# Regrouping the split-weight buffers by chunk parity, and prefetching one expert weight place before the last output projection ends

A Trainium2 kernel in raw Bass, reviewed for correctness before it was run.

## The reference

~~~python
import math
import jax, jax.numpy as jnp
from jax import lax
import numpy as np
D_MODEL = 1024
BATCH = 1
SEQ = 512
DEPTH = 1
CHUNK = 64
Q_BLOCK = 128
EPS = 1e-6
H_A = 4
DH_A = 64
W_A = H_A * 2 * DH_A
H_B = 8
DH_B = 64
W_B = H_B * DH_B
H_I = 4
D_I = 64
TOPK_MAX = 256
N_MEM = 256
H_X = 4
DH_X = D_MODEL // H_X
N_GROUPS = 4
EXP_PER_GROUP = 8
N_EXPERTS = N_GROUPS * EXP_PER_GROUP
TOP_K_INNER = 2
D_EXPERT = 512
MOE_BLOCK = 256
IN_WIDTHS = (H_A * 2 * DH_A, H_A * 2 * DH_A, H_A * 2 * DH_A, H_B * DH_B, DH_B, DH_B, H_I * D_I, D_I, H_I)
D_IN = sum(IN_WIDTHS)
IN_SPLITS = tuple(sum(IN_WIDTHS[:i + 1]) for i in range(len(IN_WIDTHS) - 1))
kernel_name = "hybrid_diff_dsa_hiermoe_block"
def rms_norm(x, g):
    xf = x.astype(jnp.float32)
    y = xf * lax.rsqrt(jnp.mean(xf * xf, axis=-1, keepdims=True) + EPS)
    return (y * g.astype(jnp.float32)).astype(x.dtype)
def alibi_slopes(n):
    return jnp.asarray([2.0 ** (-8.0 * (i + 1) / n) for i in range(n)], dtype=jnp.float32)
def to_blocks(a):
    b, s = a.shape[:2]
    a = a.reshape((b, s // Q_BLOCK, Q_BLOCK) + a.shape[2:])
    return jnp.moveaxis(a, 1, 0)
def from_blocks(o):
    o = jnp.moveaxis(o, 0, 1)
    return o.reshape((o.shape[0], o.shape[1] * o.shape[2]) + o.shape[3:])
def chunk_allowed(t, s):
    return (t[:, None] // CHUNK) >= (s[None, :] // CHUNK)
def diff_attention(q, k, v, lam, slopes):
    s_len = q.shape[1]
    pos = jnp.arange(s_len, dtype=jnp.int32)
    scale = DH_A ** -0.5
    def one_block(args):
        q_blk, t = args
        sc = jnp.einsum('bqhmd,bshmd->bhmqs', q_blk, k).astype(jnp.float32) * scale
        dist = jnp.abs(t[:, None] - pos[None, :]).astype(jnp.float32)
        sc = sc - slopes[None, :, None, None, None] * dist
        sc = jnp.where(chunk_allowed(t, pos), sc, -jnp.inf)
        p = jax.nn.softmax(sc, axis=-1)
        a = p[:, :, 0] - lam * p[:, :, 1]
        return jnp.einsum('bhqs,bshe->bqhe', a.astype(v.dtype), v)
    o = lax.map(one_block, (to_blocks(q), pos.reshape(-1, Q_BLOCK)))
    return from_blocks(o)
def dsa_attention(q, k, v, q_idx, k_idx, w_idx, slopes, k_sel):
    s_len = q.shape[1]
    pos = jnp.arange(s_len, dtype=jnp.int32)
    scale = DH_B ** -0.5
    gather = jax.vmap(lambda arr, ii: arr[ii])
    def one_block(args):
        q_blk, qi_blk, wi_blk, t = args
        dots = jnp.einsum('bqhd,bsd->bqhs', qi_blk, k_idx).astype(jnp.float32)
        isc = jnp.einsum('bqhs,bqh->bqs', jax.nn.relu(dots), wi_blk.astype(jnp.float32))
        isc = jnp.where(chunk_allowed(t, pos)[None], isc, -jnp.inf)
        top_val, top_idx = lax.top_k(isc, k_sel)
        valid = top_val > -jnp.inf
        k_g = gather(k, top_idx)
        v_g = gather(v, top_idx)
        sc = jnp.einsum('bqhd,bqkd->bhqk', q_blk, k_g).astype(jnp.float32) * scale
        dist = jnp.abs(t[None, :, None] - top_idx).astype(jnp.float32)
        sc = sc - slopes[None, :, None, None] * dist[:, None]
        sc = jnp.where(valid[:, None], sc, -jnp.inf)
        p = jax.nn.softmax(sc, axis=-1)
        return jnp.einsum('bhqk,bqkd->bqhd', p.astype(v.dtype), v_g)
    o = lax.map(one_block, (to_blocks(q), to_blocks(q_idx), to_blocks(w_idx), pos.reshape(-1, Q_BLOCK)))
    return from_blocks(o)
def memory_cross_attention(xn, memn, w_cq, w_ckv, w_co):
    b, s, d = xn.shape
    m = memn.shape[1]
    q = (xn @ w_cq).reshape(b, s, H_X, DH_X)
    k, v = jnp.split((memn @ w_ckv).reshape(m and b, m, 2, H_X, DH_X), 2, axis=2)
    k, v = k[:, :, 0], v[:, :, 0]
    sc = jnp.einsum('bshd,bmhd->bhsm', q, k).astype(jnp.float32) * (DH_X ** -0.5)
    p = jax.nn.softmax(sc, axis=-1)
    o = jnp.einsum('bhsm,bmhd->bshd', p.astype(v.dtype), v).reshape(b, s, d)
    return o @ w_co
def hier_moe(x2, w_group, b_group, w_router, b_router, w1, w3, w2):
    n, d = x2.shape
    g_logits = (x2 @ w_group).astype(jnp.float32) + b_group.astype(jnp.float32)
    p_group = jax.nn.softmax(g_logits, axis=-1)
    g_idx = jnp.argmax(g_logits, axis=-1).astype(jnp.int32)
    p_g = jnp.take_along_axis(p_group, g_idx[:, None], axis=1)[:, 0]
    e_logits = ((x2 @ w_router).astype(jnp.float32) + b_router.astype(jnp.float32)).reshape(n, N_GROUPS, EXP_PER_GROUP)
    e_in = jnp.take_along_axis(e_logits, g_idx[:, None, None], axis=1)[:, 0]
    top_p, top_i = lax.top_k(jax.nn.softmax(e_in, axis=-1), TOP_K_INNER)
    gate = p_g[:, None] * top_p / jnp.sum(top_p, axis=-1, keepdims=True)
    expert = g_idx[:, None] * EXP_PER_GROUP + top_i.astype(jnp.int32)
    flat_e = expert.reshape(-1)
    n_assign = flat_e.shape[0]
    flat_tok = jnp.repeat(jnp.arange(n, dtype=jnp.int32), TOP_K_INNER)
    flat_gate = gate.reshape(-1)
    order = jnp.argsort(flat_e)
    sorted_e = flat_e[order]
    counts = jnp.bincount(flat_e, length=N_EXPERTS).astype(jnp.int32)
    padded = (counts + MOE_BLOCK - 1) // MOE_BLOCK * MOE_BLOCK
    pad_end = jnp.cumsum(padded)
    pad_start = pad_end - padded
    start = jnp.cumsum(counts) - counts
    rank = jnp.arange(n_assign, dtype=jnp.int32) - start[sorted_e]
    dest = pad_start[sorted_e] + rank
    n_blocks = -(-n_assign // MOE_BLOCK) + N_EXPERTS
    n_slots = n_blocks * MOE_BLOCK
    slot_tok = jnp.full((n_slots,), n, dtype=jnp.int32).at[dest].set(flat_tok[order])
    slot_gate = jnp.zeros((n_slots,), jnp.float32).at[dest].set(flat_gate[order])
    block_expert = jnp.minimum(
        jnp.searchsorted(pad_end, jnp.arange(n_blocks, dtype=jnp.int32) * MOE_BLOCK, side='right'),
        N_EXPERTS - 1).astype(jnp.int32)
    x_pad = jnp.concatenate([x2, jnp.zeros((1, d), x2.dtype)], axis=0)
    def expert_block(args):
        tok, gte, e = args
        xb = x_pad[tok]
        hb = jax.nn.silu(xb @ w1[e]) * (xb @ w3[e])
        return (hb @ w2[e]) * gte[:, None].astype(x2.dtype)
    y_slots = lax.map(expert_block, (slot_tok.reshape(n_blocks, MOE_BLOCK),
                                     slot_gate.reshape(n_blocks, MOE_BLOCK), block_expert))
    y = jnp.zeros((n + 1, d), x2.dtype).at[slot_tok].add(y_slots.reshape(n_slots, d))
    return y[:n]
def setup_inputs(seed: int = 0) -> dict:
    key = jax.random.key(seed)
    ks = jax.random.split(key, 32)
    def nrm(k, shape, scale):
        return jax.random.normal(k, shape, jnp.float32) * scale
    def gain(k, shape):
        return 1.0 + 0.02 * jax.random.normal(k, shape, jnp.float32)
    L, D = DEPTH, D_MODEL
    return {
        "x": nrm(ks[0], (BATCH, SEQ, D), 1.0),
        "mem": nrm(ks[1], (BATCH, N_MEM, D), 1.0),
        "mix_norm": gain(ks[2], (L, D)),
        "w_in": nrm(ks[3], (L, D, D_IN), D ** -0.5),
        "lam_q1": nrm(ks[4], (L, DH_A), 0.1),
        "lam_k1": nrm(ks[5], (L, DH_A), 0.1),
        "lam_q2": nrm(ks[6], (L, DH_A), 0.1),
        "lam_k2": nrm(ks[7], (L, DH_A), 0.1),
        "diff_subln": gain(ks[8], (L, 2 * DH_A)),
        "w_branch_a": nrm(ks[9], (L, W_A, D), W_A ** -0.5),
        "w_branch_b": nrm(ks[10], (L, W_B, D), W_B ** -0.5),
        "w_gate": nrm(ks[11], (L, D, 2 * D), D ** -0.5),
        "b_gate": nrm(ks[12], (L, 2 * D), 0.02),
        "w_out": nrm(ks[13], (L, D, D), D ** -0.5),
        "cross_norm": gain(ks[14], (L, D)),
        "mem_norm": gain(ks[15], (L, D)),
        "w_cq": nrm(ks[16], (L, D, D), D ** -0.5),
        "w_ckv": nrm(ks[17], (L, D, 2 * D), D ** -0.5),
        "w_co": nrm(ks[18], (L, D, D), D ** -0.5),
        "ffn_norm": gain(ks[19], (L, D)),
        "w_group": nrm(ks[20], (L, D, N_GROUPS), D ** -0.5),
        "b_group": nrm(ks[21], (L, N_GROUPS), 0.01),
        "w_router": nrm(ks[22], (L, D, N_EXPERTS), D ** -0.5),
        "b_router": nrm(ks[23], (L, N_EXPERTS), 0.01),
        "w1": nrm(ks[24], (L, N_EXPERTS, D, D_EXPERT), D ** -0.5),
        "w3": nrm(ks[25], (L, N_EXPERTS, D, D_EXPERT), D ** -0.5),
        "w2": nrm(ks[26], (L, N_EXPERTS, D_EXPERT, D), D_EXPERT ** -0.5),
        "final_norm": gain(ks[27], (D,)),
    }
def reference(x, mem, mix_norm, w_in, lam_q1, lam_k1, lam_q2, lam_k2, diff_subln, w_branch_a, w_branch_b,
              w_gate, b_gate, w_out, cross_norm, mem_norm, w_cq, w_ckv, w_co, ffn_norm, w_group, b_group,
              w_router, b_router, w1, w3, w2, final_norm):
    b, s, d = x.shape
    k_sel = min(TOPK_MAX, s // 4)
    slopes_a = alibi_slopes(H_A)
    slopes_b = alibi_slopes(H_B)
    h = x
    for l in range(DEPTH):
        lambda_init = 0.8 - 0.6 * math.exp(-0.3 * l)
        xn = rms_norm(h, mix_norm[l])
        q_a, k_a, v_a, q_b, k_b, v_b, q_i, k_i, w_i = jnp.split(xn @ w_in[l], IN_SPLITS, axis=-1)
        lam = (jnp.exp(jnp.sum(lam_q1[l].astype(jnp.float32) * lam_k1[l].astype(jnp.float32)))
               - jnp.exp(jnp.sum(lam_q2[l].astype(jnp.float32) * lam_k2[l].astype(jnp.float32)))
               + lambda_init)
        y_a = diff_attention(q_a.reshape(b, s, H_A, 2, DH_A), k_a.reshape(b, s, H_A, 2, DH_A),
                             v_a.reshape(b, s, H_A, 2 * DH_A), lam, slopes_a)
        y_a = (rms_norm(y_a, diff_subln[l]) * (1.0 - lambda_init)).reshape(b, s, W_A)
        y_b = dsa_attention(q_b.reshape(b, s, H_B, DH_B), k_b, v_b,
                            q_i.reshape(b, s, H_I, D_I), k_i,
                            w_i * (H_I ** -0.5 * D_I ** -0.5), slopes_b, k_sel).reshape(b, s, W_B)
        gates = jax.nn.sigmoid((xn @ w_gate[l]).astype(jnp.float32) + b_gate[l].astype(jnp.float32)).astype(h.dtype)
        g_a, g_b = jnp.split(gates, 2, axis=-1)
        merged = g_a * (y_a @ w_branch_a[l]) + g_b * (y_b @ w_branch_b[l])
        h = h + merged @ w_out[l]
        h = h + memory_cross_attention(rms_norm(h, cross_norm[l]), rms_norm(mem, mem_norm[l]),
                                       w_cq[l], w_ckv[l], w_co[l])
        y_f = hier_moe(rms_norm(h, ffn_norm[l]).reshape(b * s, d), w_group[l], b_group[l],
                       w_router[l], b_router[l], w1[l], w3[l], w2[l])
        h = h + y_f.reshape(b, s, d)
    return rms_norm(h, final_norm)
_drawn_inputs = setup_inputs
def setup_inputs(seed=0):
    import zlib
    import numpy as np
    out = dict(_drawn_inputs(seed))
    spreads = {}
    factors = {'lam_q2': 2.759,
     'b_gate': 4.429,
     'cross_norm': 6.169,
     'mem_norm': 8.0,
     'b_group': 56.736,
     'b_router': 33.808,
     'final_norm': 9.706,
     'ffn_norm': 8.0}
    for name, (base, spread) in spreads.items():
        noise = np.random.default_rng([zlib.crc32(name.encode()), seed]).standard_normal(out[name].shape)
        drawn = base * np.exp(spread * noise) if base else spread * noise
        out[name] = __import__('jax').numpy.asarray(drawn.astype(out[name].dtype))
    for name, factor in factors.items():
        out[name] = (out[name] * factor).astype(out[name].dtype)
    return out
~~~

## The kernel before

This version passed the check below.

Parts that the change does not touch are left out, as marked.

~~~python
import math
import concourse.bass as bass
from concourse import mybir
EPS = 1e-6
D = 1024
SEQ = 512
P = 128
KT = D // P
TT = SEQ // P
CHUNK = 64
H_A, DH_A = 4, 64
H_B, DH_B = 8, 64
H_I, D_I = 4, 64
K_SEL = min(256, SEQ // 4)
N_MEM = 256
MT = N_MEM // P
H_X = 4
DH_X = D // H_X
NG, EPG = 4, 8
NE = NG * EPG
DE = 512
BLK = 64
TOPK = 2
MAX_OVER = SEQ * TOPK // (BLK + 1) + 1
N_BLOCKS = -(-(NE + MAX_OVER + 1) // 2) * 2
NQ = N_BLOCKS // 2
NOQ = NQ - NE // 2
NONE_AT = 2048
LAMBDA_INIT = 0.8 - 0.6 * math.exp(-0.3 * 0)
BIG = 1e30
TAKEN = -3e38
NROUND = K_SEL // 8
C_QA, C_KA, C_VA = 0, 512, 1024
C_QB, C_KB, C_VB = 1536, 2048, 2112
C_QI, C_KI, C_WI = 2176, 2432, 2496
def build(nc, x, mem, mix_norm, w_in, lam_q1, lam_k1, lam_q2, lam_k2, diff_subln, w_branch_a, w_branch_b,
          w_gate, b_gate, w_out, cross_norm, mem_norm, w_cq, w_ckv, w_co, ffn_norm, w_group, b_group,
          w_router, b_router, w1, w3, w2, final_norm, out):
    f32, f32r, bf16, i32 = mybir.dt.float32, mybir.dt.float32r, mybir.dt.bfloat16, mybir.dt.int32
    ACT, ALU, AX = mybir.ActivationFunctionType, mybir.AluOpType, mybir.AxisListType
    sbuf_at = [-(-nc.sbuf_base // 32) * 32]
    def region(nbytes):
        start = sbuf_at[0]
        sbuf_at[0] += -(-nbytes // 32) * 32
        return start
    def at(name, shape, dtype, start, offset=0):
        return nc.alloc_sbuf_tensor_at(name, shape, dtype, offset=start + offset)
    KB = 1024
    R_RAW = region(48 * KB)
    R_W = region(32 * KB)
    R_A = region(32 * KB)
    R_B = region(32 * KB)
    R_C = region(41 * KB)
    R_H = region(16 * KB)
    R_S = region(8 * KB - 1200)
    WORK1, DIST, ZERO = R_S, R_S + KB, R_S + 3 * KB
    small_at = [4 * KB]
    WCH = 2048
    raw = [at(f"raw{s}", [P, WCH], f32, R_RAW, 8 * KB * s) for s in range(3)]
    whi = [at(f"whi{s}", [P, WCH], f32r, R_W, 8 * KB * s) for s in range(2)]
    wlo = [at(f"wlo{s}", [P, WCH], f32r, R_W, 16 * KB + 8 * KB * s) for s in range(2)]
    E_SLOTS = [R_A, R_RAW + 32 * KB, R_B, R_RAW, R_RAW + 16 * KB, R_W, R_W + 16 * KB, R_B + 16 * KB, R_A + 16 * KB]
    NS = len(E_SLOTS)
    eraw = [at(f"eraw{s}", [P, 2 * WCH], f32, a) for s, a in enumerate(E_SLOTS)]
    xT_hi = at("xT_hi", [P, KT, SEQ], f32r, R_A)
    xT_lo = at("xT_lo", [P, KT, SEQ], f32r, R_A, 16 * KB)
    mg_hi = at("mg_hi", [P, KT, SEQ], f32r, R_A)
    mg_lo = at("mg_lo", [P, KT, SEQ], f32r, R_A, 16 * KB)
    cT_hi = at("cT_hi", [P, KT, SEQ], f32r, R_A)
    cT_lo = at("cT_lo", [P, KT, SEQ], f32r, R_A, 16 * KB)
    xf = at("xf", [P, TT, D], f32, R_A, 16 * KB)
    gates = at("gates", [P, 2 * KT, SEQ], f32, R_B)
    junk_raw = at("junk_raw", [P, D], f32, R_RAW, 44 * KB)
    junk_c = at("junk_c", [P, D], f32, R_C, 36 * KB)
    hn = at("hn", [P, TT, D], f32, R_B)
    qcT = at("qcT", [P, KT, SEQ], f32, R_B)
    oT_lo = at("oT_lo", [P, KT, SEQ], f32r, R_B, 16 * KB)
    vbwi = at("vbwi", [DH_B + H_I, SEQ], f32, R_B)
    qaT = at("qaT", [P, H_A, SEQ], f32, R_C)
    kaT = at("kaT", [P, H_A, SEQ], f32, R_C, 8 * KB)
    va = at("va", [P, TT, 512], f32, R_C, 16 * KB)
    qbT = at("qbT", [P, 4, SEQ], f32, R_C, 24 * KB)
    kbT = at("kbT", [P, SEQ], f32, R_C, 32 * KB)
    kiT = at("kiT", [P, SEQ], f32, R_C, 34 * KB)
    qiT = at("qiT", [P, 2, SEQ], f32, R_C, 36 * KB)
    vb = at("vb", [P, TT, DH_B], f32, R_C, 40 * KB)
    yaT_hi = at("yaT_hi", [P, 4, SEQ], f32r, R_C)
    yaT_lo = at("yaT_lo", [P, 4, SEQ], f32r, R_C, 8 * KB)
    ybT_hi = at("ybT_hi", [P, 4, SEQ], f32r, R_C, 16 * KB)
    ybT_lo = at("ybT_lo", [P, 4, SEQ], f32r, R_H, 8 * KB)
    mrow = at("mrow", [P, MT, D], f32, R_C)
    kcT = at("kcT", [P, KT, N_MEM], f32, R_C, 8 * KB)
    mT_hi = at("mT_hi", [P, KT, N_MEM], f32r, R_C, 16 * KB)
    mT_lo = at("mT_lo", [P, KT, N_MEM], f32r, R_C, 24 * KB)
    vc = at("vc", [P, MT, D], f32, R_C, 32 * KB)
    oT_hi = at("oT_hi", [P, KT, SEQ], f32r, R_C, 16 * KB)
    fT = at("fT", [P, KT, SEQ], f32, R_C, 16 * KB)
    gain_o = at("gain_o", [P, D], f32, R_C, 4 * KB)
    RT = 1988
    rt = at("rt", [P, RT], f32, R_C, 8 * KB)
    NW = 64
    wr = at("wr", [P, KT, NW], f32, R_C, 32 * KB)
    log_part = at("log_part", [P, SEQ], f32, R_C)
    both_rows = at("both_rows", [P, NG + NE], f32, R_C, 2 * KB)
    tri = at("tri", [P, P], bf16, R_C, 40 * KB)
    ones = at("ones", [P, P], bf16, R_C, 40 * KB + 256)
    M_bf = at("M_bf", [P, TT, NE], bf16, R_C, 40 * KB + 512)
    xrow = at("xrow", [P, TT, D], f32, R_H)
    ya = at("ya", [P, TT, 512], f32, R_H)
    h = at("h", [P, TT, D], f32, R_H)
    blk = at("blk", [P, D], f32, R_C, 16 * KB)
    XT = [at(f"XT{b}", [P, KT, P], f32, R_C, (24, 8)[b] * KB) for b in (0, 1)]
    sg = at("sg", [P, DE], f32, R_C, 20 * KB)
    Hs = at("Hs", [P, DE], f32, R_C, 22 * KB)
    HT = at("HT", [P, 4, P], f32, R_C, 28 * KB)
    gg = at("gg", [P, DE], f32, R_C, 30 * KB)
    Yh = at("Yh", [P, D], f32r, R_C)
    Yl = at("Yl", [P, D], f32r, R_C, 32 * KB)
    S = at("S", [P, SEQ], f32r, R_C, 39 * KB)
    diag = at("diag", [P, TOPK * TT, P], f32, R_C)
    slot_row = at("slot_row", [P, TOPK, SEQ], f32, R_C, 12 * KB)
    junk_t = at("junk_t", [P, D], f32, R_C, 8 * KB)
    sg_o = at("sg_o", [P, 4, BLK], f32, R_C, 20 * KB)
    gg_o = at("gg_o", [P, 4, BLK], f32, R_C, 21 * KB)
    XTo = at("XTo", [P, KT, BLK], f32, R_C, 24 * KB)
    HTo = at("HTo", [P, 4, BLK], f32, R_C, 24 * KB)
    Gs_o = at("Gs_o", [P, DE], f32, R_C, 26 * KB)
    Yo = at("Yo", [BLK, D], f32, R_C, 28 * KB)
    lane_o = at("lane_o", [P, TOPK * TT, P], bf16, R_C, 8 * KB)
    Us_o = at("Us_o", [P, DE], f32, R_C, 8 * KB)
    S_o = at("S_o", [BLK, SEQ], f32, R_C, 10 * KB)
    tab_o = at("tab_o", [BLK, TOPK, 2 * NOQ], f32, R_C, 22 * KB + 512)
    pick_o = at("pick_o", [BLK, TOPK, 2 * NOQ], f32, R_C, 22 * KB + 704)
    cur_f = at("cur_f", [BLK, 2], f32, R_C, 22 * KB + 896)
    cur_i = at("cur_i", [BLK, 1], i32, R_C, 22 * KB + 928)
    slot_i, low_i = (at(n, [P, TOPK * TT], i32, R_C, 23 * KB + 32 * i) for i, n in enumerate(("slot_i", "low_i")))
    low_f, pair_f = (at(n, [P, TOPK * TT], f32, R_C, 23 * KB + 64 + 32 * i) for i, n in enumerate(("low_f", "pair_f")))
    count_o = at("count_o", [BLK, 1], f32, R_C, 22 * KB + 960)
    c_o = at("c_o", [BLK, 1], f32, R_C, 22 * KB + 992)
    one_lane = at("one_lane", [P, TOPK * TT, P], bf16, R_C, 34 * KB)
    one_pair = at("one_pair", [P, TOPK * TT, NE // 2], f32, R_C, 36 * KB)
    by_p = at("by_p", [P, TOPK * TT, NE // 2], bf16, R_C, 36 * KB + 512)
    by_tile = at("by_tile", [P, TOPK * TT, NE // 2], bf16, R_C, 36 * KB + 768)
    by_gate = [at(f"by_gate{i}", [P, TOPK * TT, NE // 2], bf16, R_C, 37 * KB + 256 * i) for i in range(3)]
    rank_of = at("rank_of", [P, TOPK * TT, NE], f32, R_C, 38 * KB)
    far_pair = at("far_pair", [P, TOPK * TT, NOQ], f32, R_C, 36 * KB)
    far_p, far_tile, *far_gate = [at(f"far{i}", [P, TOPK * TT, NOQ], bf16, R_C, 36 * KB + 512 + 256 * i) for i in range(5)]
    sbuf = [[at(f"s{a}{m}", [P, SEQ], f32, R_RAW, (32, 36, 24)[a] * KB + 2 * KB * m) for m in (0, 1)]
            for a in range(3)]
    pT = [[at(f"pT{a}{m}", [P, TT, P], f32, R_RAW, (40, 28)[a] * KB + 2 * KB * m) for m in (0, 1)]
          for a in (0, 1)]
    cp = at("cp", [P, 2, TT, N_MEM], f32, R_RAW, 32 * KB)
    cpT = at("cpT", [P, MT, SEQ], f32, R_RAW, 40 * KB)
    def small(name, shape, dtype=f32):
        n = 4
# ... lines 156 to 158 left out
        small_at[0] += -(-n // 32) * 32
        assert small_at[0] <= 8 * KB - 1200, small_at
        return t
    work = [None, at("work1", [P, 256], f32, WORK1), at("work2", [P, 384], f32, R_RAW, 44 * KB),
            at("work3", [P, 512], f32, R_RAW, 46 * KB)]
    dist = at("dist", [P, SEQ], f32, DIST)
    ident = small("ident", [P, P])
# ... lines 166 to 174 left out
    nmax = small("nmax", [P, 3, 4])
    ssum = small("ssum", [P, 3, 4])
    rsum = small("rsum", [P, 3, 4])
    top8 = small("top8", [P, 8])
    g12 = small("g12", [P, TOPK, TT])
    slot_f = small("slot_f", [P, TOPK * TT])
    twice = small("twice", [P, TOPK * TT])
    x_at = small("x_at", [P, NE // 2], i32)
    lane_col = small("lane_col", [P, 1])
    pair_slots = small("pair_slots", [P, NE // 2])
    pair_gates = small("pair_gates", [P, NE // 2])
    gate_part = [small(f"gate_part{i}", [P, TOPK * TT], bf16) for i in range(3)]
    gate_rest = small("gate_rest", [P, TOPK * TT])
    lane = small("lane", [P, P])
    lane2 = at("lane2", [P, P], f32, ZERO, 512)
    odd_e = small("odd_e", [P, NE])
    gain_x = small("gain_x", [P, KT])
    pairs = small("pairs", [P, NQ])
    p_col = small("p_col", [P, 1])
    tile_col = small("tile_col", [P, TOPK * TT])
    blocks_o = small("blocks_o", [P, 2 * NOQ])
    over_i = small("over_i", [P, 1 + MAX_OVER], i32)
    crows = at("crows", [49, P], f32, R_RAW, 32 * KB)
    lamr = at("lamr", [P, 4, DH_A], f32, R_RAW, 34 * KB)
    lamp = at("lamp", [P, 2, DH_A], f32, R_RAW, 36 * KB)
    rt_at = [0]
    def rview(*shape):
        n = 1
        for s in shape:
            n *= s
        v = rt[:, rt_at[0]:rt_at[0] + n]
        rt_at[0] += n
        assert rt_at[0] <= RT
        return v if len(shape) == 1 else v.rearrange("p (a b) -> p a b", b=shape[1])
    rview(64)
    r_iota, r_iotam = rview(NE), rview(NE)
    r_log, r_el, r_tmp = rview(TT, NG + NE), rview(TT, NE), rview(TT, NE)
    r_oh2 = rview(TOPK * TT, NE)
    r_oh = [r_oh2[:, 0:TT, :], r_oh2[:, TT:, :]]
    r_gmax, r_m1, r_m2, r_least, r_gsum, r_e2, r_d2 = (rview(TT) for _ in range(7))
    r_goh, r_gdif, r_gexp = rview(TT, NG), rview(TT, NG), rview(TT, NG)
    r_rank = rview(TT + 1, NE)
    r_over, r_one, r_end, r_base, r_first, r_rest = (rview(NE) for _ in range(6))
    r_full = rview(SEQ // BLK - 1, NE)
    r_cmp = rview(MAX_OVER, NE)
    r_list = rview(1 + MAX_OVER)
    xrows = nc.dram_tensor("xrows", (SEQ, D), f32).ap()
    ps = [nc.alloc_psum_tensor(f"ps{b}", [P, 512], f32) for b in range(8)]
    win = w_in[0].rearrange("(k p) n -> p k n", p=P)
    wg = w_gate[0].rearrange("(k p) n -> p k n", p=P)
    wa = w_branch_a[0].rearrange("(k p) n -> p k n", p=P)
    wb = w_branch_b[0].rearrange("(k p) n -> p k n", p=P)
    wo = w_out[0].rearrange("(k p) n -> p k n", p=P)
    wcq = w_cq[0].rearrange("(k p) n -> p k n", p=P)
    wckv = w_ckv[0].rearrange("(k p) n -> p k n", p=P)
    wco = w_co[0].rearrange("(k p) n -> p k n", p=P)
    chunks = []
    def fm_chunk(src, c0):
        chunks.append((256, [(src[:, :, c0:c0 + 256], 0, KT, 0, 256)]))
        return len(chunks) - 1
    def tm_chunks(src, c0):
        for half in (0, 1):
            chunks.append((512, [(src[:, 4 * half:4 * half + 4, c0:c0 + 512], 0, 4, 0, 512)]))
        return len(chunks) - 2
    chunks.append((128, [(win[:, :, c:c + 64], 0, KT, o, 64) for o, c in ((0, C_KB), (64, C_KI))]))
    CH_K = 0
    chunks.append((68, [(win[:, :, C_VB:C_VB + 64], 0, KT, 0, 64), (win[:, :, C_WI:C_WI + 4], 0, KT, 64, 4)]))
    CH_VBWI = 1
    CH_QI = fm_chunk(win, C_QI)
    CH_QA = [fm_chunk(win, C_QA + 256 * j) for j in (0, 1)]
    CH_KA = [fm_chunk(win, C_KA + 256 * j) for j in (0, 1)]
    CH_VA = tm_chunks(win, C_VA)
    CH_QB = [fm_chunk(win, C_QB + 256 * j) for j in (0, 1)]
    CH_G = [fm_chunk(wg, 256 * j) for j in range(8)]
    CH_BR = []
    for j in range(4):
        chunks.append((256, [(wa[:, :, 256 * j:256 * j + 256], 0, 4, 0, 256),
                             (wb[:, :, 256 * j:256 * j + 256], 4, 8, 0, 256)]))
        CH_BR.append(len(chunks) - 1)
    CH_WO = [tm_chunks(wo, 512 * n) for n in (0, 1)]
    CH_CK = [fm_chunk(wckv, 256 * j) for j in range(4)]
    CH_CV = [tm_chunks(wckv, D + 512 * n) for n in (0, 1)]
    CH_CQ = [fm_chunk(wcq, 256 * j) for j in range(4)]
    CH_CO = [tm_chunks(wco, 512 * n) for n in (0, 1)]
    NCH = len(chunks)
    RING = 3
    raw_dmas = [0] * RING
    raw_need = []
    for n, (_, parts) in enumerate(chunks):
        raw_dmas[n % RING] += len(parts)
        raw_need.append(16 * raw_dmas[n % RING])
    def chunk_cols(n):
        ncol, parts = chunks[n]
        return ncol * max(k1 for _, _, k1, _, _ in parts)
    A_UNITS = [("A", qt, hd) for qt in range(TT) for hd in range(H_A)]
    B_UNITS = [("B", qt, pair) for qt in range(TT) for pair in range(H_B // 2)]
    UNITS = A_UNITS + B_UNITS
    steps = [("norm", "x"), ("cols",), ("split", 0)]
    steps += [("xT", k) for k in range(KT)] + [("split", 1)]
    def fm(n, js=(0, 1)):
        for j in js:
            steps.append(("fm", n, j))
        if n + 2 < NCH:
            steps.append(("split", n + 2))
    def tm(n, kind, between=()):
        steps.append(("tm", n, kind, 0))
        steps.append(("split", n + 2))
        steps.extend(between)
        steps.append(("tm", n, kind, 1))
        steps.extend([("tmout", n, kind)])
        if n + 3 < NCH:
            steps.append(("split", n + 3))
    fm(CH_K, (0,))
    steps.append(("vbwi",))
    steps.append(("split", CH_VBWI + 2))
    steps += [("fm", CH_QI, 0), ("vbwiT",), ("fm", CH_QI, 1), ("split", CH_QI + 2), ("lambda",)]
    selecting = [("index", qt, hd) for qt in range(1, TT) for hd in range(H_I)]
    selecting += [("topk", qt, r) for qt in range(1, TT) for r in range(NROUND)]
    def select(n=2):
        steps.extend(selecting[:n])
        del selecting[:n]
    for n in CH_QA + CH_KA:
        for j in (0, 1):
            steps.append(("fm", n, j))
            if j == 1:
                steps.append(("split", n + 2))
            select(4 if selecting[0][:2] != ("topk", 2) else 3)
    steps.append(("tm", CH_VA, "va", 0))
    select(5)
    steps += [("split", CH_VA + 2), ("score", 0), ("score", 1), ("tm", CH_VA, "va", 1)]
    select(5)
    steps += [("tmout", CH_VA, "va"), ("split", CH_VA + 3)]
    steps += [("exp", 0), ("exp", 1), ("score", 2)]
    for n in CH_QB:
        steps.append(("fm", n, 0))
        if n == CH_QB[1]:
            steps.append(("fin", 0))
        select(2)
        steps.append(("fm", n, 1))
        steps.append(("split", n + 2))
        select(2)
    gate_tiles = [(CH_G[g // 2], g % 2) for g in range(2 * KT)]
    for u in range(len(UNITS)):
        steps.append(("tr", u))
        if u + 1 < len(UNITS):
            steps.append(("fin", u + 1))
        if u + 3 < len(UNITS):
            _, qt, _ = UNITS[u + 3]
            assert not any(q <= qt for _, q, _ in selecting) or UNITS[u + 3][0] == "A"
            steps.append(("score", u + 3))
        if u + 2 < len(UNITS):
            steps.append(("exp", u + 2))
        if u % 4 == 0 and u:
            steps.append(("split", CH_G[u // 4 - 1] + 2))
        if u < 2 * len(gate_tiles):
            n, j = gate_tiles[u // 2]
            steps.append(("fm" if u % 2 else "fm_half", n, j))
        steps.append(("av", u))
        if u < 2 * TT or u >= len(A_UNITS):
            select(1)
        if u == len(UNITS) - 2:
            steps.append(("yanorm",))
    n = CH_BR[0]
    steps += [("sigmoid", 0), ("merge_b", n, 0)] + [("yT", "a", j) for j in range(4)] + [("merge_b", n, 1)]
    steps += [("split", CH_G[-1] + 2)] + [("sigmoid", i) for i in range(1, KT // 2)]
    for n in CH_BR:
        for j in (0, 1):
            steps += [("merge_b", n, j)] if n > CH_BR[0] else []
            steps += [("merge_a", n, j), ("merge", n, j)]
        steps.append(("split", n + 2))
    steps.append(("norm", "mem"))
# ... lines 346 to 368 left out
    steps += [("cav", H_X - 2), ("cfin", H_X - 1)]
    n = CH_CO[0]
    steps += [("tm", n, "co0", 0), ("ctr", H_X - 1), ("tm_last", n, "co0"), ("split", n + 2), ("cav", H_X - 1),
              ("tm", n, "co0", 1), ("tmout", n, "co0"), ("split", n + 3)]
    steps += [("tm", CH_CO[1], "co1", 0)]
    steps += [("co", 0), ("co", 1), ("fT", 0), ("hv", 0), ("hv", 1), ("hc", 0), ("hc", 1), ("hx", 0), ("co", 2), ("fT", 1),
              ("part", 0), ("hv", 2), ("hx", 1), ("co", 3), ("hc", 2), ("part", 1), ("fT", 2), ("hv", 3), ("fT", 3),
# ... lines 376 to 413 left out
    raw_loaded = [sem(f"raw_loaded{s}") for s in range(RING)]
    e_loaded = [sem(f"e_loaded{s}") for s in range(NS)]
    w_hi, w_lo, half_used = sem("w_hi"), sem("w_lo"), sem("half_used")
    in_loaded, mem_loaded, h_loaded, gain_loaded = (sem(n) for n in ("in_loaded", "mem_loaded", "h_loaded", "gain_loaded"))
# ... lines 418 to 445 left out
    NORMS, SUM_UPTO, OUT_UPTO, NORM_NO = {}, {}, {}, {}
# ... lines 447 to 453 left out
    T_NO = {}
# ... lines 455 to 459 left out
    halves = [s[1] for s in steps if s[0] == "tm" and s[3] == 0]
    def used_when(n):
        if n in halves:
            return half_used, halves.index(n) + 1
# ... lines 464 to 474 left out
    MERGES = [s for s in steps if s[0] == "merge"]
    LAST_CAV = ("cav", H_X - 1, 1)
    NPAIR = NE // 2
    SEQ_W = []
# ... lines 479 to 482 left out
    W_AT = {ec: n for n, ec in enumerate(SEQ_W)}
    def both_used(p, c):
        return W_AT[2 * p + 1, c] + 1
    HALVED = [(0, 0), (0, 1), (0, 2), (1, 0), (1, 1), (NPAIR - 1, 1), (NPAIR - 1, 2)]
    LOADS, PLACE, LAST_OF = [], {}, {}
    took = [0]
    def take_place(parts):
        slot = took[0] % NS
        took[0] += 1
        for e, c, n, start in parts:
            free_at = max([LAST_OF.get((slot, start + WCH * i), 0) for i in range(n)])
            LOADS.append((slot, start, e, c, n, free_at))
        upto = 16 * sum(load[0] == slot for load in LOADS)
        for e, c, n, start in parts:
            for i in range(n):
                PLACE[e, c + i] = slot, start + WCH * i, upto
        last = max(W_AT[e, c + n - 1] for e, c, n, _ in parts)
        for i in (0, 1):
            LAST_OF[slot, WCH * i] = last + 1
    for e, c in SEQ_W:
        if e % 2 or c % 2:
            continue
        if (e // 2, c // 2) in HALVED:
            for half in (0, 1):
                take_place([(e, c + half, 1, 0), (e + 1, c + half, 1, WCH)])
        else:
            for m in (0, 1):
                take_place([(e + m, c, 2, 0)])
    COMB = [(t, n) for t in range(TT) for n in (0, 1)]
    NC = len(COMB)
    COMB_BANK = [(6, 3, 4, 5)[i % 4] for i in range(NC)]
    def comb_bank(p, j):
        return (6, 3, 7, 1)[j % 4] if p == NPAIR - 2 and j >= NC // 2 else COMB_BANK[j]
    LAST_COMB = [(0, 0), (1, 0), (0, 1), (1, 1), (2, 0), (2, 1), (3, 0), (3, 1)]
    U_BANK = [2, 0]
    OUT_ACT = 1
    LAST_BANK = [6, 3, 1, 2, 0, 7, 4, 5]
    w1v = w1[0].rearrange("e (p k) n -> e p k n", k=8)
    w3v = w3[0].rearrange("e (p k) n -> e p k n", k=8)
    w2v = w2[0].rearrange("e (p k) n -> e p k n", k=4)
    w2v_last = w2[0].rearrange("e (k p) n -> e p k n", p=P)
    def expert_src(e, c, n):
        v = (w1v, w3v, w2v)[c // 2]
        if c >= 4 and isinstance(e, int) and e // 2 == NPAIR - 1:
            v = w2v_last
        rows = 4 if c < 4 else 2
        k = slice(rows * (c % 2), rows * (c % 2 + n))
        if isinstance(e, int):
            return v[e, :, k]
        return v[bass.ds(e, 1), :, k].rearrange("e p k n -> (e p) k n")
    def row_tile(kk):
        return slice(kk, D, 8)
    def hidden_tile(ff, p=0):
        return slice(P * ff, P * ff + P) if p == NPAIR - 1 else slice(ff, DE, 4)
    def place_view(slot, start, c, n):
        return eraw[slot][:, start:start + WCH * n].rearrange("p (k n) -> p k n", n=512 if c < 4 else D)
    block = nc.Block()
    with block:
        @block.sync
        def _(sp):
            sp.dma_start(crows[0:8, :], mix_norm[0].rearrange("(k p) -> k p", p=P)).then_inc(in_loaded, 16)
            sp.dma_start(crows[8:16, :], cross_norm[0].rearrange("(k p) -> k p", p=P)).then_inc(in_loaded, 16)
            sp.dma_start(crows[16:24, :], mem_norm[0].rearrange("(k p) -> k p", p=P)).then_inc(in_loaded, 16)
            sp.dma_start(crows[24:40, :], b_gate[0].rearrange("(k p) -> k p", p=P)).then_inc(in_loaded, 16)
            sp.dma_start(crows[40:41, :], diff_subln).then_inc(in_loaded, 16)
            sp.dma_start(crows[41:49, :], ffn_norm[0].rearrange("(k p) -> k p", p=P)).then_inc(in_loaded, 16)
            for i, v in enumerate((lam_q1, lam_k1, lam_q2, lam_k2)):
                sp.dma_start(lamr[:, i, :], v[0, :].partition_broadcast(P)).then_inc(in_loaded, 16)
            def load_chunk(n):
                if n >= RING:
                    sp.wait_ge(w_lo, n - RING + 1)
                ncol, parts = chunks[n]
                dst = raw[n % RING][:, 0:chunk_cols(n)].rearrange("p (k n) -> p k n", n=ncol)
                for src, k0, k1, c0, nc_ in parts:
                    sp.dma_start(dst[:, k0:k1, c0:c0 + nc_], src).then_inc(raw_loaded[n % RING], 16)
            def load_expert(n):
                slot, start, e, c, halves, _ = LOADS[n]
                sp.dma_start(place_view(slot, start, c, halves), expert_src(e, c, halves)).then_inc(e_loaded[slot], 16)
            def load_place(slot):
                for n in range(2 * slot, 2 * slot + 2):
                    assert LOADS[n][0] == slot
                    load_expert(n)
            for s in steps:
                if s == ("norm", "h2"):
                    b, n = use[LAST_CAV]
                    sp.wait_ge(bank_full[b], n + 1)
                    sp.dma_start(gain_x[:, :], ffn_norm[0].rearrange("(p k) -> p k", k=KT)).then_inc(gain_loaded, 16)
                    sp.dma_start(gain_o[:, :], final_norm.partition_broadcast(P)).then_inc(gain_loaded, 16)
                    sp.dma_start(wr[:, :, 0:NG], w_group[0].rearrange("(k p) n -> p k n", p=P)).then_inc(gain_loaded, 16)
                    sp.dma_start(wr[:, :, NG:NG + NE], w_router[0].rearrange("(k p) n -> p k n", p=P)).then_inc(gain_loaded, 16)
                    sp.dma_start(rt[:, 0:NG], b_group[0, :].partition_broadcast(P)).then_inc(gain_loaded, 16)
                    sp.dma_start(rt[:, NG:NG + NE], b_router[0, :].partition_broadcast(P)).then_inc(gain_loaded, 16)
                    for n in (1, 2):
                        load_place(n)
                elif s[0] == "split":
                    if s[1] == 0:
                        for n in range(RING - 1):
                            load_chunk(n)
                    if s[1] + RING - 1 < NCH:
                        load_chunk(s[1] + RING - 1)
                elif s == ("cscore", H_X - 1):
                    b, n = use["fm", CH_CQ[-1], 1]
                    sp.wait_ge(bank_full[b], n + 1)
                    load_place(0)
            for n, places in ((3, (0, 1)), (4, (2,))):
                sp.wait_ge(w_lo, [c for c in range(NCH) if c % RING in places][-1] + 1)
                load_place(n)
            b, n = use["tm", CH_CO[1], TT - 1]
            sp.wait_ge(bank_full[b], n + 1)
            for n in range(5, NS - 1):
                load_place(n)
            sp.wait_ge(xf_stored, 16 * TT)
            sp.wait_ge(blk_loaded, 16)
            load_place(NS - 1)
            for n in range(2 * NS, len(LOADS)):
                sp.wait_ge(e_wused, LOADS[n][-1])
                load_expert(n)
            sp.wait_ge(slots_done, 1)
            n_over = sp.value_load(over_i[0:1, 0:1], min_val=0, max_val=MAX_OVER)
            with sp.If(n_over > 0):
                with sp.Fori(NE, n_over + NE) as i:
                    e = sp.value_load(over_i[0:1, bass.ds(i - (NE - 1), 1)], min_val=0, max_val=NE - 1)
                    sp.wait_ge(e_wused, len(SEQ_W))
                    sp.wait_ge(over_pe, i * 5 - (NE * 5 - 1))
                    for c in range(6):
                        sp.dma_start(place_view(c // 2, WCH * (c % 2), c, 1), expert_src(e, c, 1)).then_inc(over_loaded, 16)
            for t in (0, 2, 1, 3):
                sp.wait_ge(out_scaled[t], 1)
                sp.dma_start(out[0, P * t:P * t + P, :], h[:, t, :]).then_inc(out_done, 16)
            sp.wait_ge(out_done, 16 * TT)
        @block.gpsimd
        def _(pool):
            links = [0]
            def link(ins):
                links[0] += 1
                ins.then_inc(pool_chain, 1)
                pool.wait_ge(pool_chain, links[0])
            link(pool.memset(ident[:, :], 0.0))
            link(pool.affine_select(out=ident[:, :], in_=ident[:, :], compare_op=ALU.not_equal, fill=1.0,
                                    base=0, pattern=[[-1, P]], channel_multiplier=1))
            link(pool.memset(ones_f[:, :], 1.0))
            pool.iota(dist[:, :], pattern=[[-1, SEQ]], base=SEQ - P, channel_multiplier=1,
                      allow_small_or_imprecise_dtypes=True).then_inc(const_done, 1)
            for row, second, rank in ((lane, BLK, 1), (lane2, 1, 2)):
                for half in (0, 1):
                    places = row[:, BLK * half:BLK * half + BLK].rearrange("p (x m u) -> p x m u", m=8, u=4)
                    for odd, up, base in ((0, 1, 0), (1, -1, 15)):
                        pool.iota(places[:, :, :, odd::2], pattern=[[32 * rank, 2], [up * rank, 8], [16 * rank, 2]],
                                  base=base * rank + second * half, channel_multiplier=0, allow_small_or_imprecise_dtypes=True)
            for dst, pattern, base, up in ((pairs, [[2 * BLK, NQ]], 0, 0), (odd_e, [[0, NE // 2], [1, 2]], 0, 0), (p_col, [[0, 1]], 0, 1),
                                           (tile_col, [[0, TOPK], [P, TT]], -NONE_AT, 0),
                                           (blocks_o, [[1, 2], [2, NOQ]], 0, 0)):
                pool.iota(dst[:, :], pattern=pattern, base=base, channel_multiplier=up, allow_small_or_imprecise_dtypes=True)
            pool.wait_ge(mg_low, len(MERGES))
            pool.dma_start(mrow[:, :, :], mem[0].rearrange("(t p) n -> p t n", p=P)).then_inc(mem_loaded, 16)
            pool.dma_start(h[:, :, :], x[0].rearrange("(t p) n -> p t n", p=P)).then_inc(h_loaded, 16)
            b, n = use[LAST_CAV]
            pool.wait_ge(bank_full[b], n + 1)
            link(pool.memset(wr[:, :, NG + NE:], 0.0))
            link(pool.memset(ones[:, :], 1.0))
            link(pool.affine_select(out=tri[:, :], in_=ones[:, :], compare_op=ALU.is_gt, fill=0.0,
                                    base=0, pattern=[[1, P]], channel_multiplier=-1))
            pool.iota(rt[:, 64:64 + NE], pattern=[[1, NE]], base=0, channel_multiplier=0,
                      allow_small_or_imprecise_dtypes=True).then_inc(const_done, 1)
            def take_pair(p):
                pool.memset(blk[:, :], 0.0).then_inc(cleared, 1)
                pool.wait_ge(cleared, p + 1)
                if p == 0:
                    pool.wait_ge(xf_stored, 16 * TT)
                    pool.wait_ge(x_found, 1)
                pool.indirect_dma_start(out=blk[:, :], out_offset=None, in_=xrows,
                                        in_offset=bass.IndirectOffsetOnAxis(ap=x_at[:, p:p + 1], axis=0),
                                        bounds_check=SEQ - 1, oob_is_err=False).then_inc(blk_loaded, 16)
            pool.wait_ge(onehots, 1)
            take_pair(0)
            pool.wait_ge(xt_done, 1)
            take_pair(1)
            for p in range(2, NPAIR):
                pool.wait_ge(xt_done, p)
                take_pair(p)
            pool.wait_ge(slots_done, 1)
            n_over = pool.value_load(over_i[0:1, 0:1], min_val=0, max_val=MAX_OVER)
            with pool.If(n_over > 0):
                with pool.Fori(NE, n_over + NE) as i:
                    pool.wait_ge(over_found, i - (NE - 1))
                    pool.sem_inc(over_seen, 1)
                    pool.memset(blk[0:BLK, :], 0.0).then_inc(over_clear, 1)
                    pool.wait_ge(over_clear, i - (NE - 1))
                    pool.sem_inc(over_seen, 1)
                    pool.indirect_dma_start(out=blk[0:BLK, :], out_offset=None, in_=xrows,
                                            in_offset=bass.IndirectOffsetOnAxis(ap=cur_i[:, 0:1], axis=0),
                                            bounds_check=SEQ - 1, oob_is_err=False).then_inc(over_x, 16)
            pool.wait_ge(out_rooted, 2)
            pool.wait_ge(out_by_root, 1)
            pool.tensor_tensor(h[:, OUT_ACT, :], h[:, OUT_ACT, :], gain_o[:, :], ALU.mult).then_inc(out_scaled[OUT_ACT], 1)
        @block.scalar
        def _(act):
# ... lines 680 to 714 left out
            for s in steps:
# ... lines 716 to 727 left out
                elif kind == "co":
# ... lines 729 to 731 left out
                    act.wait_ge(n_sum, SUM_UPTO["h1"] + t)
                    copied("tm", CH_CO[1], t)
                    act.activation(junk_c[:, :], h[:, t, :], ACT.Square, accum_out=ss[:, t:t + 1]).then_inc(n_sum, 1)
                elif kind == "hv":
# ... lines 736 to 754 left out
                elif kind == "split":
                    n = s[1]
                    act.wait_ge(raw_loaded[n % RING], raw_need[n])
                    if n >= 2:
                        act.wait_ge(*used_when(n - 2))
                    w = chunk_cols(n)
                    act.activation(whi[n % 2][:, 0:w], raw[n % RING][:, 0:w], ACT.Copy).then_inc(w_hi, 1)
                elif kind in ("xT", "mT", "cT"):
                    k = s[1]
# ... lines 764 to 975 left out
        def _(dve):
# ... lines 977 to 1019 left out
            for s in steps:
# ... lines 1021 to 1039 left out
                elif kind == "split":
                    n = s[1]
                    w = chunk_cols(n)
                    dve.wait_ge(w_hi, n + 1)
                    dve.tensor_tensor(wlo[n % 2][:, 0:w], raw[n % RING][:, 0:w],
                                      whi[n % 2][:, 0:w].bitcast(f32), ALU.subtract).then_inc(w_lo, 1)
                elif kind in ("xT", "mT", "cT"):
                    k = s[1]
# ... lines 1048 to 1131 left out
                elif kind == "co":
                    t = s[1]
                    v = h[:, t, 512:1024]
                    dve.tensor_tensor(v, tile_of("tm", CH_CO[1], t)[:, :], v, ALU.add).then_inc(freed("tm", CH_CO[1], t), 1)
                    if t == 0:
                        dve.wait_ge(gain_loaded, 16 * 6)
# ... lines 1138 to 1416 left out
        def _(pe):
# ... lines 1418 to 1431 left out
            def wview(n):
                ncol = chunks[n][0]
                return (w[n % 2][:, 0:chunk_cols(n)].rearrange("p (k n) -> p k n", n=ncol) for w in (whi, wlo))
            def pair_table(o, one_lane, lanes, values):
                for j in range(TOPK * TT):
# ... lines 1437 to 1440 left out
            IDLE_BANK = [b for b in range(8) if b not in [use[k][0] for k in (("logits",), ("rank",), ("x_at",))]][0]
# ... lines 1442 to 1444 left out
            for s in steps:
# ... lines 1446 to 1461 left out
                elif kind == "fT":
                    t = s[1]
                    copied("tm", CH_CO[1], t)
                    for half in (0, 1):
                        o = opened(*s, half)
# ... lines 1467 to 1470 left out
                elif kind == "co":
                    t = s[1]
                    n = CH_CO[1]
                    pe.wait_ge(w_lo, n + 2)
                    bhi, blo = wview(n + 1)
# ... lines 1476 to 1894 left out
_INS = ["x", "mem", "mix_norm", "w_in", "lam_q1", "lam_k1", "lam_q2", "lam_k2", "diff_subln", "w_branch_a",
        "w_branch_b", "w_gate", "b_gate", "w_out", "cross_norm", "mem_norm", "w_cq", "w_ckv", "w_co", "ffn_norm",
        "w_group", "b_group", "w_router", "b_router", "w1", "w3", "w2", "final_norm"]
def kernel(**inputs):
# ... lines 1899 to 1903 left out
    for name in _INS:
        a = np.ascontiguousarray(inputs[name])
        arrays[f"in_{name}"] = a
        args[name] = nc.dram_tensor(f"in_{name}", a.shape, mybir.dt.from_np(a.dtype), kind="ExternalInput").ap()
    out = nc.dram_tensor("out", (1, SEQ, D), mybir.dt.float32, kind="ExternalOutput").ap()
# ... lines 1909 to 1911 left out
~~~

## The change

The high and low parts of a weight chunk now lie side by side, so each chunk parity owns one 16 KB half of `R_W`. The last cross-attention output projection reads chunk `CH_CO[1]` from one half and the next chunk from the other. Expert place 5 is put over the half that is finished first, and its load is issued as soon as the first half of that projection has run, ahead of the projection's last bank. Expert weights should then begin to arrive earlier, while the remaining projection steps and the router still run.

~~~diff
--- before.py
+++ after.py
@@ -56,11 +56,12 @@
     WORK1, DIST, ZERO = R_S, R_S + KB, R_S + 3 * KB
     small_at = [4 * KB]
     WCH = 2048
     raw = [at(f"raw{s}", [P, WCH], f32, R_RAW, 8 * KB * s) for s in range(3)]
-    whi = [at(f"whi{s}", [P, WCH], f32r, R_W, 8 * KB * s) for s in range(2)]
-    wlo = [at(f"wlo{s}", [P, WCH], f32r, R_W, 16 * KB + 8 * KB * s) for s in range(2)]
-    E_SLOTS = [R_A, R_RAW + 32 * KB, R_B, R_RAW, R_RAW + 16 * KB, R_W, R_W + 16 * KB, R_B + 16 * KB, R_A + 16 * KB]
+    whi = [at(f"whi{s}", [P, WCH], f32r, R_W, 16 * KB * s) for s in range(2)]
+    wlo = [at(f"wlo{s}", [P, WCH], f32r, R_W, 16 * KB * s + 8 * KB) for s in range(2)]
+    CO_PART = 1
+    E_SLOTS = [R_A, R_RAW + 32 * KB, R_B, R_RAW, R_RAW + 16 * KB, R_W + 16 * KB * CO_PART, R_W + 16 * KB * (1 - CO_PART), R_B + 16 * KB, R_A + 16 * KB]
     NS = len(E_SLOTS)
     eraw = [at(f"eraw{s}", [P, 2 * WCH], f32, a) for s, a in enumerate(E_SLOTS)]
     xT_hi = at("xT_hi", [P, KT, SEQ], f32r, R_A)
     xT_lo = at("xT_lo", [P, KT, SEQ], f32r, R_A, 16 * KB)
@@ -256,8 +257,9 @@
     CH_CV = [tm_chunks(wckv, D + 512 * n) for n in (0, 1)]
     CH_CQ = [fm_chunk(wcq, 256 * j) for j in range(4)]
     CH_CO = [tm_chunks(wco, 512 * n) for n in (0, 1)]
     NCH = len(chunks)
+    assert CH_CO[1] % 2 == CO_PART
     RING = 3
     raw_dmas = [0] * RING
     raw_need = []
     for n, (_, parts) in enumerate(chunks):
@@ -586,11 +588,13 @@
                     load_place(0)
             for n, places in ((3, (0, 1)), (4, (2,))):
                 sp.wait_ge(w_lo, [c for c in range(NCH) if c % RING in places][-1] + 1)
                 load_place(n)
+            sp.wait_ge(*used_when(CH_CO[1]))
+            load_place(5)
             b, n = use["tm", CH_CO[1], TT - 1]
             sp.wait_ge(bank_full[b], n + 1)
-            for n in range(5, NS - 1):
+            for n in range(6, NS - 1):
                 load_place(n)
             sp.wait_ge(xf_stored, 16 * TT)
             sp.wait_ge(blk_loaded, 16)
             load_place(NS - 1)
~~~

## The check

The check is the build for the chip, then a run in the instruction-level simulator with its race detector on. The run must end, and the outputs must be finite and agree with the reference within bounds. The ways it can end:

A. it passes
B. a data race: two accesses to the same memory (SBUF, PSUM or DRAM) that nothing orders, a PSUM bank conflict among them
C. a semaphore race: a wait that different increments can meet, or an increment or clear that is not ordered with a wait and can change what the wait sees
D. deadlock or hang: instructions wait on each other for ever, whether the build finds the cycle, the simulator stops, or the run times out
E. NaN or inf turns up in an output or on the way
F. wrong values: finite, but they differ from the reference by more than the check allows
G. a read of memory that was never written or still holds another tile's data, or an access out of bounds
H. the build refuses the kernel: no space, an operand or instruction that the hardware rules do not allow, or a check of the builder such as low-precision accumulation
I. the chip stops the program with an error

## The review, before the run

**Chunk numbers and the assert.** Counting `chunks` gives K 0, VB/WI 1, QI 2, QA 3-4, KA 5-6, VA 7-8, QB 9-10 and gates 11-18. Then come branches 19-22, WO 23-26, CK 27-30, CV 31-34, CQ 35-38 and CO 39-42. So `CH_CO[1]` is 41, `NCH` is 43, and `assert CH_CO[1] % 2 == CO_PART` holds.

**New layout.** `whi[0]`/`wlo[0]` cover `R_W` 0-16 KB and `whi[1]`/`wlo[1]` cover 16-32 KB. The largest chunk is 2048 fp32 columns, or 8 KB, so nothing spills. `wview(n)` and both split handlers address `whi[n % 2]` and `wlo[n % 2]` separately. No visible code relies on the two `whi` buffers being adjacent. In the shown allocations only these four buffers and two expert places use `R_W`.

**Place 5 against chunk 41.** `E_SLOTS[5]` is now `R_W + 16 KB`, exactly the bytes of chunk 41. Three engines touched them.
- ACT wrote `whi[1]` and signalled `w_hi`.
- DVE read it, wrote `wlo[1]`, and signalled `w_lo`.
- PE read both in `("tm", CH_CO[1], "co1", 0)`.

SP has already waited for `w_lo` 43 (chunk 42, since 42 % 3 = 0), so both split engines are finished with chunk 41. There is no split 43 to write the half again. The PE read is closed by `sp.wait_ge(*used_when(CH_CO[1]))`.

**Does PE return to chunk 41?** The `co` step on PE waits `pe.wait_ge(w_lo, n + 2)` and takes `bhi, blo = wview(n + 1)`. That is chunk 42, parity 0, in the other half. The early DMA does not touch those bytes.

**Place 6.** It now lies over chunk 42's half. `range(6, NS - 1)` loads it only after `bank_full` of `use["tm", CH_CO[1], TT - 1]`, which follows PE's last read of chunk 42. Place 7, over `oT_lo`, keeps the same wait.

**Semaphore value.** `halves` collects `tm` steps whose last field is 0, and the step for chunk 41 is among them. `tm_last` has a different name and is not counted. If WO and CV use the visible `tm` pattern, the order is 7, 23, 25, 31, 33, 39, 41 and the wait is for 7. `used_when` returns the semaphore and count for such a chunk, so unpacking is right. ACT waiting on the same semaphore at lower counts is harmless.

**Least trusted place.** In the old code `used_when` was called only as `used_when(n - 2)` in splits, at most for chunk 40. The seventh increment of `half_used` therefore had no waiter, and the PE `tm` body is left out. If that body skips the increment for `co1`, SP waits for ever and the expert loads never arrive. If it fires before the last token tile, the DMA races PE. The separate `tm_last` step exists only for `co0`. An increment on the last matmul of every first half is the natural form, and existing splits already need it for the other halves.

**Deadlock otherwise.** All 43 chunk loads and the gain loads precede the new wait in SP order. PE's first half of `co1` needs none of the expert loads that follow. The new event also comes earlier than the bank wait it precedes.

**Expert accounting.** `LOADS`, `PLACE` and `LAST_OF` depend on slot numbers, which are unchanged. Place 5 still loads `LOADS[10]` and `LOADS[11]`, and `load_place` asserts the slot. `e_loaded[5]` still reaches 32 before any reload. Overflow experts use places 0 to 2, whose addresses did not move.

**Numerics, shapes and initialisation.** Operands and arithmetic order are unchanged. The two loads fill the same `eraw` view at a new base that is 32-byte aligned.

Chances: A 88%, B 4%, C 1%, D 5%, E 0.3%, F 0.7%, G 0.5%, H 0.4%, I 0.1%.

Forecast: A

## The result

The version passed the check. It also gave the right result on a Trainium2 chip.

## An earlier try

An earlier version of this change failed with a data race:

~~~text
RaceCondition: Single-core race (core 0)
WRITE(eraw5_61) without proper synchronization with prior op READ(whi1_53) which is PE instruction #2382, but this WRITE is only synchronized with PE instructions through #2343. The current op is SDMA packets on HWDGE queue of SP (qSPDynamicHW) engines 0,1,2,3,4,5,6,7,8,9,10,11,12,13,14,15 (#75 on engine 0).
Prior Instruction I-7102 :  PE Matmult out=[dt.float32@ps1_set:[[512, 128], [1, 512]]] in=[dt.float32r@whi1_53_set:[[2048, 128], [1, 512]], dt.float32r@oT_lo_77_set+384:[[4096, 128], [1, 128]]] start_tensor_calc=False stop_tensor_calc=False tile_size=(128, 128) tile_position=(0, 0) 
Current Instruction I-331 :  SP DMACopy wait:S[bank_full1]>=37 out=[dt.float32@eraw5_61_set:[[4096, 128], [1, 2048]]] in=[dt.float32@in_w1_set+1050624:[[4096, 128], [1, 2048]]] queue=qSPDynamicHW mode=Copy oob_is_err=True cce_op=AluOpType.bypass single_packet=False ant_dge_precooked=True  update:S[e_loaded5]+=16
~~~

From that version to this one:

~~~diff
--- before.py
+++ after.py
@@ -252,19 +252,19 @@
         chunks.append((256, [(wa[:, :, 256 * j:256 * j + 256], 0, 4, 0, 256),
                              (wb[:, :, 256 * j:256 * j + 256], 4, 8, 0, 256)]))
         CH_BR.append(len(chunks) - 1)
     CH_WO = [tm_chunks(wo, 512 * n) for n in (0, 1)]
     CH_CK = [fm_chunk(wckv, 256 * j) for j in range(4)]
     CH_CV = [tm_chunks(wckv, D + 512 * n) for n in (0, 1)]
     CH_CQ = [fm_chunk(wcq, 256 * j) for j in range(4)]
     CH_CO = [tm_chunks(wco, 512 * n) for n in (0, 1)]
     NCH = len(chunks)
-    assert CH_CO[0] % 2 == CO_PART
+    assert CH_CO[1] % 2 == CO_PART
     RING = 3
     raw_dmas = [0] * RING
     raw_need = []
     for n, (_, parts) in enumerate(chunks):
         raw_dmas[n % RING] += len(parts)
         raw_need.append(16 * raw_dmas[n % RING])
     def chunk_cols(n):
         ncol, parts = chunks[n]
         return ncol * max(k1 for _, _, k1, _, _ in parts)
@@ -583,23 +583,24 @@
                     if s[1] + RING - 1 < NCH:
                         load_chunk(s[1] + RING - 1)
                 elif s == ("cscore", H_X - 1):
                     b, n = use["fm", CH_CQ[-1], 1]
                     sp.wait_ge(bank_full[b], n + 1)
                     load_place(0)
             for n, places in ((3, (0, 1)), (4, (2,))):
                 sp.wait_ge(w_lo, [c for c in range(NCH) if c % RING in places][-1] + 1)
                 load_place(n)
-            for chunk, places in ((CH_CO[0], (5,)), (CH_CO[1], range(6, NS - 1))):
-                b, n = use["tm", chunk, TT - 1]
-                sp.wait_ge(bank_full[b], n + 1)
-                for n in places:
-                    load_place(n)
+            sp.wait_ge(*used_when(CH_CO[1]))
+            load_place(5)
+            b, n = use["tm", CH_CO[1], TT - 1]
+            sp.wait_ge(bank_full[b], n + 1)
+            for n in range(6, NS - 1):
+                load_place(n)
             sp.wait_ge(xf_stored, 16 * TT)
             sp.wait_ge(blk_loaded, 16)
             load_place(NS - 1)
             for n in range(2 * NS, len(LOADS)):
                 sp.wait_ge(e_wused, LOADS[n][-1])
                 load_expert(n)
             sp.wait_ge(slots_done, 1)
             n_over = sp.value_load(over_i[0:1, 0:1], min_val=0, max_val=MAX_OVER)
             with sp.If(n_over > 0):
~~~

## Which parts matter

Each of these was run through the same check:

- the change without its part at lines 260 to 260 (from `RING = 3`) of the kernel before: passed the check
- the change without its part at lines 590 to 592 (from `b, n = use["tm", CH_CO[1], TT - 1]`) of the kernel before: passed the check

## Why

**Place 5 against chunk 41.** `E_SLOTS[5]` is now `R_W + 16 * KB * CO_PART`, the bytes of `whi[1]` and `wlo[1]`. By the chunk list `CH_CO[0]` is 39, `CH_CO[1]` is 41 and `NCH` is 43, so the last chunk to use that half is 41.

ACT and DVE are finished with it before SP gets here. The wait ahead of place 3 is for `w_lo` 43, because chunk 42 has remainder 0 modulo 3. The remaining reader is PE in `("tm", CH_CO[1], "co1", 0)`. It is closed by `sp.wait_ge(*used_when(CH_CO[1]))`, which for a chunk in `halves` returns `half_used` and its place in the list.

**The earlier try decides this point.** It issued place 5 after the bank of `use["tm", CH_CO[0], TT - 1]`, printed as `wait:S[bank_full1]>=37`. That covers PE only `through #2343`.

The racing read is #2382, of `whi1` against `oT_lo_77_set+384`, which is contraction tile 0 and token tile 3. A filled bank for the `co0` tile means that chunks 39 and 40 have been read for it. A later read of `whi1` is therefore chunk 41, the first half of `co1`. Odd chunk 39 and odd chunk 41 share one half, so the end of `co0` does not free it.

The earlier `assert CH_CO[0] % 2 == CO_PART` held as well, since 39 and 41 are both odd. Neither form of the assert tests which event the load waits for. The run without the new assert passed, so it guards future chunk counts and does no work in this build.

**The four `co` steps.** PE waits `pe.wait_ge(w_lo, n + 2)` and takes `bhi, blo = wview(n + 1)`, which is chunk 42 in the other half. Grouping `whi` and `wlo` by parity is what keeps these reads clear of place 5. In the old layout place 5 covered `whi[0]` and `whi[1]`, so an early load could have written over `whi[0]` of chunk 42 while `co` still read it. That combination was not run.

**Place 6.** It covers chunk 42's half and keeps the later wait on `bank_full` of `use["tm", CH_CO[1], TT - 1]`. Had it moved ahead with place 5, the same kind of race would follow (not run).

**The semaphore count.** `used_when(CH_CO[1])` needs an increment that the PE body, left out above, must make. The run ended, so the increment exists. The race detector was silent, so it is ordered after PE's reads of chunk 41. An increment fired before the last token tile would have raced as in the earlier try, and a missing one would have left SP waiting (neither run).

**The layout alone.** The run without the hunk at lines 590 to 592 passed. The regrouped buffers with the old load order therefore pass the check on their own, and the early load is a separate step that needs its own wait.

**Expert accounting.** `LOADS` and `PLACE` go by slot number, and `load_place` asserts the slot. The change swaps the base addresses of places 5 and 6 and leaves this accounting as it was.

**Not settled.** No run shows whether the early load saves time. The exact value waited for (7, if the tail steps follow the visible `tm` pattern) cannot be read from the shown lines.

## On a chip

This version gave the right result on a Trainium2 chip, so little is left open about its values, although one right run does not cover every timing. The order rests on `half_used` being raised when the last matmul on chunk 41 completes, for example by that matmul itself: the Trainium skill's PSUM page says that an increment on a trailing sequencer instruction does not signal completion, and the line that raises it is left out above.

## The review in hindsight

The forecast was right. The deciding steps were that the `co` steps read chunk 42 in the other half, and that chunk 41's PE reads are closed by `used_when(CH_CO[1])`. It also placed its doubt well: the left-out PE body had to raise `half_used` after the last token tile of the first half, and the passing run shows that it does.

One small flaw: "In the old code `used_when` was called only as `used_when(n - 2)` in splits" and "had no waiter" were stated as facts, though much of the kernel was left out.

The review counted 39 and 41 but did not remark that they share a parity. Hence `assert CH_CO[1] % 2 == CO_PART` says which half is meant and nothing about when it is free. The earlier try went wrong exactly there.

## What to carry to other kernels

When a load is moved earlier into a buffer that alternates by parity, find the last chunk that uses that half and check that the load waits for every engine that still reads or writes that chunk. An earlier chunk of the same parity passes the same parity assert, and a wait for it can still leave a race, as the earlier try showed. Check that what is still being read lies in the other half; the layout change and the earlier load are two steps, and here the layout passed alone.
